# A change to a kernel

A Trainium2 kernel in raw Bass. Each change is traced through the code before it is run; then its result is given, and at the end why.

## The inputs

From the reference program:

~~~python
D_MODEL = 1024
BATCH = 1
SEQ = 512
DEPTH = 1
MIX_WIDTH = D_MODEL
MOBA_HEADS = 4
MOBA_WIDTH = MIX_WIDTH // 4
MOBA_DH = MOBA_WIDTH // MOBA_HEADS
MOBA_BLOCK = 256
MOBA_TOPK = 3
MOBA_Q_CHUNK = 16
MLSTM_HEADS = 4
MLSTM_WIDTH = MIX_WIDTH // 2
MLSTM_DV = MLSTM_WIDTH // MLSTM_HEADS
MLSTM_DQK = MLSTM_DV // 2
MLSTM_CHUNK = 64
MLSTM_CONV = 4
NSA_HEADS = 4
NSA_WIDTH = MIX_WIDTH - MOBA_WIDTH - MLSTM_WIDTH
NSA_DH = NSA_WIDTH // NSA_HEADS
NSA_CMP_LEN = 32
NSA_CMP_STRIDE = 16
NSA_CMP_HIDDEN = 256
NSA_SEL_BLOCK = 64
NSA_TOPN = 8
NSA_WINDOW = 512
NSA_Q_CHUNK = 64
D_FF = 4 * D_MODEL
NORM_EPS = 1e-6
NEG_INF = -1e30
IN_SPLITS = (
    MOBA_WIDTH, MOBA_WIDTH, MOBA_WIDTH,
    MLSTM_HEADS * MLSTM_DQK, MLSTM_HEADS * MLSTM_DQK,
    MLSTM_WIDTH, MLSTM_WIDTH,
    MLSTM_HEADS, MLSTM_HEADS,
    NSA_WIDTH,
    NSA_DH, NSA_DH, NSA_DH, NSA_DH, NSA_DH, NSA_DH,
    3 * NSA_HEADS,
)
D_IN = sum(IN_SPLITS)
kernel_name = 'hybrid_moba_mlstm_nsa_trunk'
def setup_inputs(seed: int = 0) -> dict:
    key = jax.random.key(seed)
    ks = jax.random.split(key, 14)
    f32 = jnp.float32
    def normal(k, shape, scale):
        return jax.random.normal(k, shape, f32) * scale
    qk_width = 2 * MLSTM_HEADS * MLSTM_DQK
    i_bias = normal(ks[5], (DEPTH, MLSTM_HEADS), 0.1)
    f_bias = jnp.linspace(3.0, 6.0, MLSTM_HEADS, dtype=f32)[None, :] + normal(ks[6], (DEPTH, MLSTM_HEADS), 0.1)
    return {
        'x': normal(ks[0], (BATCH, SEQ, D_MODEL), 1.0),
        'norm_g': 1.0 + normal(ks[1], (DEPTH, 4, D_MODEL), 0.02),
        'w_in': normal(ks[2], (DEPTH, D_MODEL, D_IN), D_MODEL ** -0.5),
        'mlstm_conv_w': normal(ks[3], (DEPTH, MLSTM_CONV, qk_width), MLSTM_CONV ** -0.5),
        'mlstm_conv_b': normal(ks[4], (DEPTH, qk_width), 0.02),
        'mlstm_gate_b': jnp.stack([i_bias, f_bias], axis=1),
        'nsa_cmp_pe': normal(ks[7], (DEPTH, 2, NSA_CMP_LEN, NSA_DH), 0.02),
        'nsa_cmp_w1': normal(ks[8], (DEPTH, 2, NSA_CMP_LEN * NSA_DH, NSA_CMP_HIDDEN), (NSA_CMP_LEN * NSA_DH) ** -0.5),
        'nsa_cmp_w2': normal(ks[9], (DEPTH, 2, NSA_CMP_HIDDEN, NSA_DH), NSA_CMP_HIDDEN ** -0.5),
        'head_g': 1.0 + normal(ks[10], (DEPTH, MIX_WIDTH), 0.02),
        'w_out': normal(ks[11], (DEPTH, MIX_WIDTH, D_MODEL), MIX_WIDTH ** -0.5),
        'w_mlp1': normal(ks[12], (DEPTH, D_MODEL, D_FF), D_MODEL ** -0.5),
        'w_mlp2': normal(ks[13], (DEPTH, D_FF, D_MODEL), D_FF ** -0.5),
    }
def setup_inputs(seed=0):
    import zlib
    import numpy as np
    out = dict(_drawn_inputs(seed))
    spreads = {}
    factors = {'mlstm_conv_b': 7.032, 'nsa_cmp_pe': 5.116, 'head_g': 3.844}
    for name, (base, spread) in spreads.items():
        noise = np.random.default_rng([zlib.crc32(name.encode()), seed]).standard_normal(out[name].shape)
        drawn = base * np.exp(spread * noise) if base else spread * noise
        out[name] = jnp.asarray(drawn.astype(out[name].dtype))
    for name, factor in factors.items():
        out[name] = (out[name] * factor).astype(out[name].dtype)
    return out
~~~

## The kernel

This version passes the check below. Parts that the changes do not touch are left out, as marked.

~~~python
from contextlib import ExitStack
import concourse.bass as bass
from concourse import mybir
ALU = mybir.AluOpType
ACT = mybir.ActivationFunctionType
AX = mybir.AxisListType
F32 = mybir.dt.float32
F32R = mybir.dt.float32r
BF16 = mybir.dt.bfloat16
I32 = mybir.dt.int32
P = 128
SEQ = 512
D = 1024
NT = SEQ // P
NC = D // P
DH = 64
DV = 128
# ... lines 18 to 21 left out
CMP_STRIDE, CMP_LEN, CMP_HID = 16, 32, 256
NCMP = (SEQ - CMP_LEN) // CMP_STRIDE + 1
NP_ = NCMP + 1
MQ, MK, MV, LQ, LK, LV, LO, LI, LF, NQ, KC, VC, KSL, VSL, KWN, VWN, NG, DIN = (
    0, 256, 512, 768, 1024, 1280, 1792, 2304, 2308, 2312, 2568, 2632, 2696, 2760, 2824, 2888, 2952, 2964)
BV, BS, BW, BG, BI, BF, BN = 0, 256, 320, 384, 396, 400, 404
CHUNK = 2048
RAW = 2
C_LV, C_B, C_LQ, C_LK, C_LO, C_KVS, C_NQ, C_MQ, C_MK, C_CMP, C_WO, C_MLP = 0, 2, 4, 5, 6, 8, 9, 10, 11, 12, 16, 20
FB = 4
NB = FF // P // FB
J_LV, J_B, J_CONV, J_LO, J_LI, J_LF, J_KV, J_KS, J_NQ, J_GC, J_MQ, J_MK, J_H = (
    0, 4, 8, 12, 16, 17, 18, 19, 20, 22, 23, 27, 31)
# ... lines 35 to 45 stand in the diff
CHUNK_ORDER = [*range(C_MQ), C_CMP + 2, C_CMP + 3, *range(C_MQ, C_CMP + 2), *range(C_WO, C_MLP)]
# ... lines 47 to 81 left out
SLOT = {s: n for n, s in enumerate(SLOTS)}
# ... lines 83 to 93 left out
def raw_slot(c):
# ... lines 95 to 101 stand in the diff
        cursor = [base]
        def at(name, shape, dt, offset):
            return nc.alloc_sbuf_tensor_at(name, shape, dt, offset=offset)
        def put(name, shape, dt):
            size = 2 if dt == BF16 else 4
            for d in shape[1:]:
                size *= d
            size = (size + 63) // 64 * 64
            cursor[0] += size
            return at(name, shape, dt, cursor[0] - size)
        raw = [put(f"raw{r}", [P, CHUNK], F32) for r in range(RAW)]
# ... lines 113 to 115 left out
        xT_h = put("xT_h", [P, NC, SEQ], F32R)
        xT_l = put("xT_l", [P, NC, SEQ], F32R)
# ... lines 118 to 123 left out
        xres = put("xres", [P, NT, D], F32)
        gain_a = put("gain_a", [P, D], F32)
        ident = put("ident", [P, P], F32)
        zero1 = put("zero1", [P, 1], F32)
        eps1 = put("eps1", [P, 1], F32)
        stat = put("stat", [P, 256], F32)
        o_dead = cursor[0]
        identb = put("identb", [P, P], BF16)
# ... lines 132 to 140 stand in the diff
        peT = put("peT", [P, CMP_LEN], F32)
        junkb = put("junkb", [P, DV], F32)
        wide = put("wide", [P, 48], F32)
# ... lines 144 to 149 left out
        gel = put("gel", [P, 2, 2 * NP_], F32)
        gelr = put("gelr", [P, 2, HEADS, NP_], F32)
        o_cg = cursor[0]
# ... lines 153 to 159 stand in the diff
        ring_l.append(at("ring_l3", [P, CHUNK], F32R, o_a + 8320))
        y = at("y", [P, NT, D], F32, o_a + 16512)
        o_m = o_a + 32896
        mqT = at("mqT", [P, 2, SEQ], F32, o_m)
        mkT = at("mkT", [P, 2, SEQ], F32, o_m + 4096)
        nqT = at("nqT", [P, 2, SEQ], F32, o_m + 8192)
# ... lines 166 to 168 left out
        kselT = at("kselT", [P, SEQ], F32, o_m + 12288)
        kwinT = at("kwinT", [P, SEQ], F32, o_m + 14336)
        zB = at("zB", [P, NT, BN], F32, o_m + 16384)
        hid = at("hid", [P, NT, HEADS, DV + 1], F32, o_m + 22848)
        mq_st = at("mq_st", [P, HEADS, SEQ], F32R, o_m + 22848)
        o_p = o_m + 31104
        probs = at("probs", [P, 3, SEQ], F32, o_p)
# ... lines 176 to 186 stand in the diff
        work = at("work", [P, SEQ], F32, o_p + 8192)
        ysq = at("ysq", [P, SEQ], F32, o_p + 10240)
        junk = at("junk", [P, D], F32, o_p + 8192)
# ... lines 190 to 213 left out
        ps = ctx.enter_context(nc.psum_tensor("ps", [P, 8, 512], F32))
        SS_X, SS_ML, SS_NSA, SS_MB, SS_O, SS_X1, SS_Y = 0, 4, 20, 36, 52, 56, 60
        R_X, R_ML, R_NSA, R_MB, R_O, R_X1, R_Y = 68, 72, 88, 104, 120, 124, 128
# ... lines 217 to 231 left out
        def sem(name):
# ... lines 233 to 244 stand in the diff
        nq_hi, nq_lo_ready, nk_hi, nk_lo_ready = (sem(n) for n in ("nq_hi", "nq_lo_ready", "nk_hi", "nk_lo_ready"))
# ... lines 246 to 249 left out
        stored = sem("stored")
# ... lines 251 to 262 stand in the diff
        conv_lin, conv_acc, conv_sig = sem("conv_lin"), sem("conv_acc"), sem("conv_sig")
        silu_done = sem("silu_done")
        blk_ready = sem("blk_ready")
        ks_ready, fold_ready = sem("ks_ready"), sem("fold_ready")
# ... lines 267 to 292 left out
        def reads(n):
            return (read_v if READER[n] == "v" else read_a), READER[:n + 1].count(READER[n])
# ... lines 295 to 307 left out
            return (up_done, s[1] + 1) if s[0] == "up" else (down_done, PER_STRASSEN * s[1] + 2 * (s[2] + 1))
# ... lines 309 to 314 stand in the diff
            if n == 0:
                return lo_first, len(SHARED) + 1
            return (sum_lo, SUMS.index(n) + 1) if by_sums(n) else (lo_done, SLOT0 + POOL_SLOTS.index(n) + 1)
# ... lines 318 to 336 left out
        def chunk_parts(c):
            def kn(lo, n, k0=0, kn_=NC):
                return w_in[0, k0 * P:(k0 + kn_) * P, lo:lo + n].rearrange("(k p) n -> p k n", p=P)
            if c in (C_B, C_B + 1):
                k0 = 4 * (c - C_B)
# ... lines 342 to 363 left out
        def grid(t, c):
            n = chunk_parts(c)[0]
            return t[:, 0:size(c)].rearrange("p (k n) -> p k n", n=n)
        block = ctx.enter_context(nc.Block())
        @block.sync
        def _(sp):
            def load_chunk(c):
                if c == C_CMP + 2:
                    sp.wait_ge(silu_done, 4)
                elif c == C_CMP + 3:
                    pass
                elif C_WO <= c < C_WO + RAW:
                    sp.wait_ge(cmp_used, c - C_WO + 1)
                elif c >= RAW:
                    sp.wait_ge(lo_done, split_no(c - RAW) + 1)
                    if c - RAW in SHARED and raw_slot(c) < RAW:
                        sp.wait_ge(lo_first, SHARED.index(c - RAW) + 1)
                    if c == 2:
                        sp.wait_ge(first_used, 1)
                    if c == 3:
                        sp.wait_ge(job_done, J_LV + 1)
                view = grid(raw[raw_slot(c)], c)
                parts = chunk_parts(c)[1]
                k0 = 0
                for j, ((n0, n), src) in enumerate(parts):
                    if C_CMP <= c < C_WO:
                        dst = view[DH * j:DH * j + DH, :, :]
                    elif C_WO <= c:
                        kk = src.shape[1]
                        dst = view[:, k0:k0 + kk, :]
                        k0 += kk
# ... lines 395 to 427 stand in the diff
                        p, m = divmod(h, 2)
# ... lines 429 to 439 left out
            def load_down(b):
# ... lines 441 to 446 left out
                src = w2[0, 512 * b:512 * b + 512, :].rearrange("(q f p) n -> p q f n", q=2, f=2)
# ... lines 448 to 612 left out
        def _(act):
            def high_half(c):
                act.wait_ge(raw_in[c % RAW], raw_full(c))
                if c == C_WO + 2:
                    act.wait_ge(ml_p, 2 * NT)
                if c == C_WO + 3:
                    act.wait_ge(ml_o, len(ML_UNITS))
                elif c >= 3:
                    act.wait_ge(*released(ring_previous(c)))
                n, r = size(c), ring_slot(c)
                nc.scalar.activation(ring_h[r][:, 0:n], raw[c % RAW][:, 0:n], ACT.Copy).then_inc(hi_done, 1)
# ... lines 624 to 628 left out
            def x_root(t):
                act.wait_ge(x_in[t], 16)
                nc.scalar.activation(junk[:], xres[:, t, :], ACT.Square,
                                     accum_out=stat[:, SS_X + t:SS_X + t + 1]).then_inc(x_sq, 1)
# ... lines 633 to 681 stand in the diff
                act.wait_ge(conv_acc, n + 1)
                nc.scalar.activation(sig[:, n % 2, :], qkT[:, n, :], ACT.Sigmoid).then_inc(conv_sig, 1)
# ... lines 684 to 690 left out
            act.wait_ge(*reads(J_B + NT - 1))
            nc.scalar.activation(gt[:], zB[:, :, BG:BG + 12], ACT.Sigmoid).then_inc(gates_ready, 1)
# ... lines 693 to 699 stand in the diff
            act.wait_ge(lf_step, 1)
# ... lines 701 to 732 stand in the diff
            act.wait_ge(gcol_ready, 1)
            for h in range(HEADS):
                if h == 2:
                    act.wait_ge(job_done, J_MK + 2)
# ... lines 737 to 743 stand in the diff
                for j in range(NT):
                    last = nc.scalar.activation(decay(h, slice(j, NT), j),
                                                ps[:, J_MB[h] % 8, j * P:SEQ].rearrange("p (i t) -> p i t", t=P),
                                                ACT.Exp, scale=-1.0, bias=gcol[:, j, h:h + 1])
                last.then_inc(read_a, 1)
                act.wait_ge(read_a, reads(J_MB[h])[1])
                nc.scalar.activation(zero1[:], zero1[:], ACT.Copy).then_inc(w_exp, 1)
# ... lines 751 to 768 left out
            def moba_high(n):
# ... lines 770 to 772 left out
                if kind == "k":
                    if h == 0:
                        act.wait_ge(cs_done, 1)
                        act.wait_ge(read_v, reads(J_MK + 1)[1])
                    if h == 2:
                        act.wait_ge(co_done, 2)
                    nc.scalar.activation(mk_st[p][r, m, :], mkT[r, p, :], ACT.Copy).then_inc(mk_hi, 1)
# ... lines 780 to 786 stand in the diff
                    ml_evict(u - 1)
                if u == 1:
                    act.wait_ge(gelu_arg, 1)
                    nc.scalar.activation(cg[:, 3], cg[:, 2], ACT.Exp, scale=-1.5957691216057308).then_inc(gelu_exp, 1)
                if u == 3:
                    act.wait_ge(kv_cmp, 1)
                    nc.scalar.activation(kcT[:], ps[:, 4, 0:NP_], ACT.Copy).then_inc(kc_ready, 1)
# ... lines 794 to 1012 left out
        def _(dve):
# ... lines 1014 to 1033 left out
            def rsqrt1(ss, r, root, n, squared, count, offset=-0.5 * EPS):
# ... lines 1035 to 1038 left out
                link(nc.vector.reciprocal(yv, stat[:, root:root + 1]))
# ... lines 1040 to 1113 stand in the diff
                        qkT[:, n, back:SEQ], ps[:, (J_CONV + n) % 8, 0:SEQ - back],
                        cols[:, 4 * (3 - back) + n:4 * (3 - back) + n + 1], qkT[:, n, back:SEQ], ALU.mult, ALU.add)
                    if back < 3:
                        link(ins)
                    else:
                        ins.then_inc(read_v, 1)
                dve.wait_ge(read_v, reads(J_CONV + n)[1])
# ... lines 1121 to 1129 left out
            dve.wait_ge(job_done, J_LI + 1)
            nc.vector.scalar_tensor_tensor(g_row[:, 1, :], ps[0:HEADS, J_LI % 8, :], gb[:, 0:1], g_row[:, 0, :],
                                           ALU.add, ALU.subtract).then_inc(read_v, 1)
# ... lines 1133 to 1138 stand in the diff
            dve.wait_ge(job_done, J_GC + 1)
            nc.vector.tensor_copy(m_split[:, 0, :], g_row[:, 2, :]).then_inc(m_ready, 1)
# ... lines 1141 to 1148 stand in the diff
            dve.wait_ge(job_done, J_H + 1)
            for j in range(2):
                last = nc.vector.tensor_copy(hsb[:, j, :], ps[:, CMP_BANK[j], 0:CMP_HID])
            last.then_inc(read_v, 1)
            dve.wait_ge(job_done, J_H + 2)
            nc.vector.tensor_copy(cg[:, 0], ps[:, HT_BANK, 0:4 * NP_].rearrange("p (t n) -> p t n", t=2)).then_inc(read_v, 1)
# ... lines 1155 to 1523 left out
            n0, n1, held = parts[1]
# ... lines 1525 to 1534 left out
        def _(pe):
            def mm3(o, sh, sl, mh, ml, start, stop):
                nc.tensor.matmul(o, sh, mh, start=start, stop=False)
                nc.tensor.matmul(o, sh, ml, start=False, stop=False)
                return nc.tensor.matmul(o, sl, mh, start=False, stop=stop)
            def bank_free(n):
                if n >= 8:
                    pe.wait_ge(*reads(n - 8))
            def chunk(c):
                pe.wait_ge(lo_done, split_no(c) + 1)
                if c in SHARED:
# ... lines 1546 to 1558 stand in the diff
                    nc.tensor.matmul(ps[:, 0, :], ident[:], four, start=True, stop=True)
            def first_group():
                pe.wait_ge(consts, 2)
# ... lines 1562 to 1618 stand in the diff
                    for t in range(NT):
                        if q == 0:
                            bank_free(j0 + t)
                        for k in range(4):
                            kk = 4 * q + k
                            last = mm3(ps[:, (j0 + t) % 8, 0:n], xT_h[:, kk, t * P:(t + 1) * P], xT_l[:, kk, t * P:(t + 1) * P],
                                       wh[:, k, :], wl[:, k, :], kk == 0, kk == NC - 1)
                        if q == 1:
                            last.then_inc(job_done, 1)
                        elif t == NT - 1:
                            last.then_inc(part_used, 1)
            def feature_group(j0, c):
# ... lines 1631 to 1638 stand in the diff
                    last.then_inc(job_done, 1)
            first_group()
# ... lines 1641 to 1650 stand in the diff
            pe.wait_ge(*reads(J_B + NT - 1))
            for job, b0 in ((J_LI, BI), (J_LF, BF)):
# ... lines 1653 to 1655 left out
                last.then_inc(job_done, 1)
# ... lines 1657 to 1665 left out
            def spread(h):
# ... lines 1667 to 1670 left out
                nc.tensor.matmul(ps[:, J_MB[h] % 8, :], sel[:, h, :], m_split[:, 1, :], start=False, stop=True).then_inc(job_done, 1)
# ... lines 1672 to 1676 left out
            spread(3)
# ... lines 1678 to 1683 stand in the diff
                pe.wait_ge(raw_in[raw_slot(c)], raw_full(c))
                w = grid(raw[raw_slot(c)], c)
# ... lines 1686 to 1942 left out
            def down_last():
                slots = [mlp_slot(SLOT["down", LAST, j]) for j in range(4)]
                pe.wait_ge(al_ready, 2 * LAST + FB)
                for t in range(NT):
# ... lines 1947 to 1949 left out
                    for n0, n1 in pieces:
# ... lines 1951 to 1956 left out
                        for f in range(FB):
                            wh, wl = slots[2 * e + f // 2]
# ... lines 1959 to 1969 left out
            for b in range(LAST):
# ... lines 1971 to 1974 left out
                if b < LAST - 1:
# ... lines 1976 to 1991 stand in the diff
    build(nc, *args, o)
    r = run_bass_kernel_spmd(nc, [arrays], core_ids=[0])
    return r.results[0]["out_0"]
~~~

## The check

Each version is built for the chip and then run in the instruction-level simulator with its race detector on. The run must end, and the outputs must be finite and agree with the reference within bounds. A version can fail by a data race, a semaphore race, a deadlock, NaN or inf, wrong values, a read of memory that it has not written, or a refusal by the build. The simulator fills memory that was never written with NaN and refuses most reads of bytes that still belong to an earlier tile.

## Change 1, to the kernel above

~~~diff
--- before.py
+++ after.py
@@ -35,11 +35,11 @@
 J_MB = (25, 26, 29, 30)
 NJOB = 33
 HT_BANK = 4
-PARAM_BANK = 3
-X_BANK = [4, 2, 6, 6]
+G_BANK = 3
+X_BANK = [6, 4, 6, 4]
 X_ORDER = [1, 2, 3, 0]
 ROW_BANK = 3
-READER = "vvvv" "vvvv" "vvvv" "aaaa" "v" "v" "a" "a" "aa" "a" "aa" "aa" "vv" "aa" "vv"
+READER = "vvvv" "vvvv" "vvvv" "aaaa" "v" "v" "v" "v" "vv" "a" "vv" "aa" "vv" "aa" "vv"
 K_ORDER = [2, 3, 4, 5, 6, 7, 0, 1]
 PAIRS = [("sel", 0), ("sel", 1), ("win", 0), ("win", 1), ("moba", 0), ("moba", 1)]
 SHARED = ()
@@ -95,7 +95,7 @@
     return {C_CMP + 2: 2, C_CMP + 3: 3}.get(c, c % RAW)
 def split_no(c):
     return c if c < C_CMP else c - (C_WO - C_CMP)
-def build(nc, x, norm_g, w_in, conv_w, conv_b, gate_b, cmp_pe, cmp_w1, cmp_w2, head_g, w_out, w1, w2, out):
+def build(nc, x, norm_g, w_in, gate_b, cmp_w1, cmp_w2, w_out, w1, w2, x_turned, col_params, pe_turned, out):
     ctx = ExitStack()
     with ctx:
         base = (nc.sbuf_base + 63) // 64 * 64
@@ -132,9 +132,7 @@
         mask_s = put("mask_s", [P, P], BF16)
         mask_c = put("mask_c", [P, NT, 2, NP_], BF16)
         vis = put("vis", [P, NT], F32)
-        rows = put("rows", [28, P], F32)
         cols = put("cols", [P, 28], F32)
-        pe_rows = put("pe_rows", [CMP_LEN, P], F32)
         gb = put("gb", [HEADS, 2], F32)
         w2k = put("w2k", [P, 2, 2, DH], F32)
         w2v = put("w2v", [P, 2, DH], F32)
@@ -153,7 +151,7 @@
         cg = put("cg", [P, 4, 2, 2 * NP_], F32)
         hsb = at("hsb", [P, 2, CMP_HID], F32, o_cg)
         sel = at("sel", [HEADS, HEADS, P], F32R, o_cg)
-        o_a = cursor[0]
+        cursor[0] = o_a = max(cursor[0], o_dead + 8192)
         lv1 = at("lv1", [P, NT, HEADS, DV + 1], F32, o_a)
         qkT = at("qkT", [P, 4, SEQ], F32, o_a + 8320)
         ring_h.append(at("ring_h3", [P, CHUNK], F32R, o_a))
@@ -176,11 +174,8 @@
         probsT = at("probsT", [P, 3, SEQ], F32, o_p + 6144)
         sig = at("sig", [P, 2, SEQ], F32, o_p)
         oT = at("oT", [P, SEQ], F32, o_p + 6144)
-        g_rows = at("g_rows", [NC, P], F32, o_p)
-        g_cols = at("g_cols", [P, NC], F32, o_p + 512)
-        ones_sq = at("ones_sq", [P, P], F32, o_p + 1024)
-        rstd_diag = at("rstd_diag", [P, 2, P], F32, o_p + 1536)
-        x_row = at("x_row", [P, P], F32, o_p + 2560)
+        x_land = at("x_land", [P, NC + NT * D], F32, o_a + 16512)
+        x_row = at("x_row", [P, SEQ], F32, o_a + 16512 + 3072)
         xf = at("xf", [P, NC, P], F32, o_m + 4096)
         blk = at("blk", [P, CMP_LEN, NP_], F32, o_p + 8192)
         raw += [at("raw2", [P, CHUNK], F32, o_p), at("raw3", [P, CHUNK], F32, o_m + 22848)]
@@ -233,12 +228,12 @@
             return ctx.enter_context(nc.semaphore(name))
         x_in = [sem(f"x_in{t}") for t in range(NT)]
         small_in = sem("small_in")
-        gain0_in, g_cols_t, g_cols_ready, ones_set = sem("gain0_in"), sem("g_cols_t"), sem("g_cols_ready"), sem("ones_set")
-        first_t, first_used, xf_ready = sem("first_t"), sem("first_used"), sem("xf_ready")
-        diag_ready, row_done, xn_ready, x_scaled = sem("diag_ready"), sem("row_done"), sem("xn_ready"), sem("x_scaled")
-        x1_half, row1_done, x_row_ready = sem("x1_half"), sem("row1_done"), sem("x_row_ready")
-        x1_gained, held_set = sem("x1_gained"), sem("held_set")
-        lv_half = [sem("lv_half0"), sem("lv_half1")]
+        params_in, gain_set, row_done, x_row_ready, conv_row = (
+            sem(n) for n in ("params_in", "gain_set", "row_done", "x_row_ready", "conv_row"))
+        first_half, first_used, xf_ready = sem("first_half"), sem("first_used"), sem("xf_ready")
+        x_land_in = [sem(f"x_land_in{t}") for t in range(NT)]
+        x_scaled, held_set = sem("x_scaled"), sem("held_set")
+        lv_k, lv_half = [sem("lv_k0"), sem("lv_k1")], sem("lv_half")
         hi_first, x_rstd = sem("hi_first"), sem("x_rstd")
         gain1_in, gain2_in, gain3_in = sem("gain1_in"), sem("gain2_in"), sem("gain3_in")
         raw_in = [sem(f"raw_in{r}") for r in range(RAW + 2)]
@@ -251,12 +246,9 @@
         consts = sem("consts")
         hi_done, lo_done = sem("hi_done"), sem("lo_done")
         part_used, cmp_used = sem("part_used"), sem("cmp_used")
-        x_sq, hn_ready, xt_done, xh_ready, xl_ready = (sem(n) for n in
-                                                      ("x_sq", "hn_ready", "xt_done", "xh_ready", "xl_ready"))
+        x_sq, xh_ready, xl_ready = sem("x_sq"), sem("xh_ready"), sem("xl_ready")
         lo_first = sem("lo_first")
         eps_set, root_done = sem("eps_set"), sem("root_done")
-        params_t = sem("params_t")
-        params_ready = sem("params_ready")
         job_done = sem("job_done")
         read_v, read_a = sem("read_v"), sem("read_a")
         chain = sem("chain")
@@ -309,6 +301,10 @@
         def slot(ring, n):
             return ring[[1, 2, 0, 3][n // 2 % 4]][:, 1024 * (n % 2):1024 * (n % 2) + 1024].rearrange(
                 "p (k n) -> p k n", k=8 if SLOTS[n][0] == "up" else 2)
+        gain_cols = x_land[:, 0:NC]
+        def x_tile(t, k0=0, k1=NC):
+            n0 = NC + D * t
+            return x_land[:, n0 + P * k0:n0 + P * k1].rearrange("p (c q) -> p c q", q=P)
         def squares_of(q):
             return ps[:, up_bank(2 * q):up_bank(2 * q) + 2, :].rearrange("p b (a t) -> p (b a) t", a=2)
         def slot_low(n):
@@ -395,33 +391,35 @@
                     else:
                         dst = view[:, :, n0:n0 + n]
                     sp.dma_start(dst, src).then_inc(raw_in[raw_slot(c)], 16)
-            def load_lv(q, half):
+            def load_lv(q, k0, k1, done):
                 view, src = grid(raw[q], C_LV + q), chunk_parts(C_LV + q)[1][0][1]
-                k = slice(2 * half, 2 * half + 2)
-                sp.dma_start(view[:, k, :], src[:, k, :]).then_inc(raw_in[q] if half else lv_half[q], 16)
+                sp.dma_start(view[:, k0:k1, :], src[:, k0:k1, :]).then_inc(done, 16)
+            def load_turned(n0, n1, done):
+                sp.dma_start(x_land[:, n0:n1], x_turned[:, n0:n1]).then_inc(done, 16)
             def load_x(t):
                 sp.dma_start(xres[:, t, :], x[0, t * P:(t + 1) * P, :]).then_inc(x_in[t], 16)
-            load_x(0)
-            load_lv(0, 0)
-            load_lv(0, 1)
-            load_x(1)
-            load_lv(1, 0)
-            load_lv(1, 1)
-            load_x(2)
-            load_x(3)
-            sp.dma_start(rows[0:16, :], conv_w[0].rearrange("k (c p) -> (k c) p", p=P)).then_inc(small_in, 16)
-            sp.dma_start(rows[16:20, :], conv_b[0].rearrange("(c p) -> c p", p=P)).then_inc(small_in, 16)
-            sp.dma_start(rows[20:28, :], head_g[0].rearrange("(c p) -> c p", p=P)).then_inc(small_in, 16)
-            sp.dma_start(pe_rows[:].rearrange("l (j d) -> l j d", j=2), cmp_pe[0].rearrange("j l d -> l j d")).then_inc(small_in, 16)
+            load_turned(0, NC + D // 2, first_half)
+            load_lv(0, 0, 1, lv_k[0])
+            load_lv(0, 1, 2, lv_k[1])
+            load_lv(0, 2, 4, raw_in[0])
+            load_turned(NC + D // 2, NC + D, x_land_in[0])
+            load_lv(1, 0, 2, lv_half)
+            load_turned(NC + D, NC + 2 * D, x_land_in[1])
+            load_lv(1, 2, 4, raw_in[1])
+            load_turned(NC + 2 * D, NC + 3 * D, x_land_in[2])
+            load_turned(NC + 3 * D, NC + 4 * D, x_land_in[3])
+            load_chunk(2)
+            for t in range(NT):
+                load_x(t)
+            sp.dma_start(cols[:], col_params).then_inc(params_in, 16)
+            sp.dma_start(peT[:], pe_turned).then_inc(params_in, 16)
             with nc.allow_non_contiguous_dma(reason="eight gate biases"):
-                sp.dma_start(gb[:], gate_b[0].rearrange("j h -> h j")).then_inc(small_in, 16)
-            load_chunk(2)
+                sp.dma_start(gb[:], gate_b[0].rearrange("j h -> h j")).then_inc(params_in, 16)
             for s in range(2):
                 sp.dma_start(w2k[:, :, s, :], cmp_w2[0, 0].rearrange("(t p) d -> p t d", p=P)).then_inc(small_in, 16)
             sp.dma_start(w2v[:], cmp_w2[0, 1].rearrange("(t p) d -> p t d", p=P)).then_inc(small_in, 16)
             for c in CHUNK_ORDER[3:]:
                 if c == C_WO:
-                    sp.wait_ge(hn_ready, NT - 2)
                     sp.dma_start(gain_a[:], norm_g[0, 1:2, :].to_broadcast([P, D])).then_inc(gain1_in, 16)
                 if c == C_WO + 2:
                     for h in range(HEADS):
@@ -633,49 +631,43 @@
                 act.wait_ge(x_sq, t + 1)
                 root(SS_X + t, ROOT + t)
             def lv_high(q, half):
-                act.wait_ge(raw_in[q] if half else lv_half[q], 16)
+                if half:
+                    act.wait_ge(raw_in[q], 16)
+                elif q:
+                    act.wait_ge(lv_half, 16)
+                else:
+                    act.wait_ge(lv_k[0], 16)
+                    act.wait_ge(lv_k[1], 16)
                 n = slice(1024 * half, 1024 * half + 1024)
                 nc.scalar.activation(ring_h[q][:, n], raw[q][:, n], ACT.Copy).then_inc(hi_done if half else hi_first, 1)
-            def x_scale(t):
-                act.wait_ge(x_rstd, t + 1)
-                nc.scalar.activation(y[:, t, :], xres[:, t, :], ACT.Copy, scale=stat[:, R_X + t:R_X + t + 1]).then_inc(hn_ready, 1)
-            def x_diag(t):
-                act.wait_ge(x_rstd, t + 1)
-                nc.scalar.activation(rstd_diag[:, t, :], ident[:], ACT.Copy, scale=stat[:, R_X + t:R_X + t + 1]).then_inc(diag_ready, 1)
             def x_high(t):
                 for b in range(2):
-                    if t:
-                        act.wait_ge(x_scaled, 2 * X_ORDER.index(t) + b + 1)
-                    else:
-                        act.wait_ge(xn_ready, b + 1)
+                    act.wait_ge(x_scaled, 2 * X_ORDER.index(t) + b + 1)
                     nc.scalar.activation(xT_h[:, 4 * b:4 * b + 4, t * P:(t + 1) * P],
                                          ps[:, X_BANK[t] + b, :].rearrange("p (c q) -> p c q", c=4),
                                          ACT.Copy).then_inc(xh_ready, 1)
-            act.dma_start(g_rows[:], norm_g[0, 0, :].rearrange("(c p) -> c p", p=P)).then_inc(gain0_in, 16)
-            x_root(0)
+            act.wait_ge(first_half, 16)
+            for k in range(4):
+                nc.scalar.activation(xf[:, k, :], x_tile(0)[:, k, :], ACT.Copy, scale=gain_cols[:, k:k + 1]).then_inc(xf_ready, 1)
+                if k == 0:
+                    nc.scalar.activation(ps[:, G_BANK, 0:NC], gain_cols, ACT.Copy).then_inc(gain_set, 1)
             lv_high(0, 0)
             lv_high(0, 1)
-            act.wait_ge(consts, 2)
-            x_diag(0)
-            x_root(1)
             lv_high(1, 0)
-            x_diag(1)
+            x_high(1)
             lv_high(1, 1)
-            x_high(1)
-            x_root(2)
-            x_scale(2)
-            x_root(3)
             x_high(2)
-            x_scale(3)
-            high_half(2)
             x_high(3)
             x_high(0)
+            high_half(2)
+            for t in range(NT):
+                x_root(t)
             for c in (3, 4, 5, 6):
                 high_half(c)
             def conv_linear(n):
-                act.wait_ge(job_done, J_CONV + n + 1)
+                act.wait_ge(conv_row, n + 1)
                 if n == 0:
-                    act.wait_ge(params_ready, 1)
+                    act.wait_ge(params_in, 48)
                 nc.scalar.activation(qkT[:, n, :], ps[:, (J_CONV + n) % 8, :], ACT.Identity,
                                      scale=cols[:, 12 + n:13 + n], bias=cols[:, 16 + n:17 + n]).then_inc(conv_lin, 1)
             def conv_sigmoid(n):
@@ -693,7 +685,9 @@
             high_half(8)
             for t in range(NT):
                 act.wait_ge(job_done, J_LO + t + 1)
-                nc.scalar.activation(y[:, t, 256:768], ps[:, (J_LO + t) % 8, :], ACT.Sigmoid).then_inc(read_a, 1)
+                act.wait_ge(x_rstd, t + 1)
+                nc.scalar.activation(y[:, t, 256:768], ps[:, (J_LO + t) % 8, :], ACT.Sigmoid,
+                                     scale=stat[:, R_X + t:R_X + t + 1]).then_inc(read_a, 1)
             high_half(9)
             act.wait_ge(job_done, J_LF + 1)
             nc.scalar.activation(g_row[:, 0, :], ps[0:HEADS, J_LF % 8, :], ACT.Abs, bias=gb[:, 1:2]).then_inc(lf_step, 1)
@@ -701,32 +695,17 @@
             nc.scalar.activation(g_row[:, 0, :], g_row[:, 0, :], ACT.Exp, scale=-1.0).then_inc(lf_step, 1)
             act.wait_ge(lf_step, 2)
             nc.scalar.activation(g_row[:, 0, :], g_row[:, 0, :], ACT.Ln, bias=1.0).then_inc(lf_ready, 1)
-            act.wait_ge(job_done, J_KV + 1)
-            act.wait_ge(params_ready, 2)
             nc.scalar.activation(blk[:, :, NCMP], peT[:], ACT.Copy).then_inc(blk_ready, 1)
-            for a in range(2):
-                src = ps[:, J_KV % 8, :].rearrange("p (n b) -> p b n", b=16)[:, :, a:a + NCMP]
-                last = nc.scalar.activation(blk[:, 16 * a:16 * a + 16, 0:NCMP], src, ACT.Copy)
-                last.then_inc(read_a if a else blk_ready, 1)
-            act.wait_ge(job_done, J_KS + 1)
-            nc.scalar.activation(kselT[0:DH, :], ps[0:DH, J_KS % 8, :], ACT.Copy).then_inc(ks_ready, 1)
-            nc.scalar.activation(kwinT[DH:P, :], ps[DH:P, J_KS % 8, :], ACT.Copy).then_inc(read_a, 1)
             act.wait_ge(ks_ready, 1)
             act.dma_start(kselT[DH:P, :], kselT[0:DH, :]).then_inc(dup_in, 16)
-            act.wait_ge(read_a, reads(J_KS)[1])
+            act.wait_ge(*reads(J_KS))
             act.dma_start(kwinT[0:DH, :], kwinT[DH:P, :]).then_inc(dup_in, 16)
             high_half(10)
-            for p in range(2):
-                act.wait_ge(job_done, J_NQ + p + 1)
-                nc.scalar.activation(nqT[:, p, :], ps[:, (J_NQ + p) % 8, :], ACT.Copy, scale=DH ** -0.5).then_inc(read_a, 1)
             act.wait_ge(job_done, J_GC + 1)
             nc.scalar.activation(gcol[:].rearrange("p t h -> p (t h)"), ps[:, J_GC % 8, 0:16], ACT.Copy).then_inc(gcol_ready, 1)
             nc.scalar.activation(emc[:].rearrange("p t h -> p (t h)"), ps[:, J_GC % 8, 16:32], ACT.Exp,
                                  scale=-1.0).then_inc(read_a, 1)
             high_half(11)
-            for p in range(2):
-                act.wait_ge(job_done, J_MQ + p + 1)
-                nc.scalar.activation(mqT[:, p, :], ps[:, (J_MQ + p) % 8, :], ACT.Copy, scale=DH ** -0.5).then_inc(read_a, 1)
             def nq_high(h):
                 r = half_rows(h % 2)
                 nc.scalar.activation(nq_st[r, h, :], nqT[r, h // 2, :], ACT.Copy).then_inc(nq_hi, 1)
@@ -737,7 +716,7 @@
                     act.wait_ge(dup_in, 32)
                     for k, keys_ in enumerate((kselT, kwinT)):
                         nc.scalar.activation(nk_st[:, k, :], keys_[:], ACT.Copy).then_inc(nk_hi, 1)
-                    act.wait_ge(read_a, reads(J_NQ + 1)[1])
+                    act.wait_ge(*reads(J_NQ + 1))
                     nq_high(0)
                     nq_high(1)
                 act.wait_ge(job_done, J_MB[h] + 1)
@@ -780,7 +759,7 @@
                 else:
                     act.wait_ge(ml_y, h + 1)
                     if h == 0:
-                        act.wait_ge(read_a, reads(J_MQ + 1)[1])
+                        act.wait_ge(*reads(J_MQ + 1))
                     nc.scalar.activation(mq_st[r, h, :], mqT[r, p, :], ACT.Copy).then_inc(mq_hi, 1)
             for u in range(len(ML_UNITS)):
                 if u >= 1:
@@ -1040,74 +1019,55 @@
                 link(nc.vector.tensor_scalar(a, v, yv, yv, ALU.mult, ALU.mult))
                 return nc.vector.tensor_scalar(yv, a, 1.5, yv, ALU.add, ALU.mult)
             nc.vector.memset(eps1[:], EPS).then_inc(eps_set, 1)
-            nc.vector.memset(ones_sq[:], 1.0).then_inc(ones_set, 1)
             link(nc.vector.memset(lv1[:, :, :, DV:DV + 1], 1.0))
-            def gain_cols(b):
-                return g_cols[:, 4 * b:4 * b + 4].rearrange("p (c o) -> p c o", o=1).to_broadcast([P, 4, P])
             def x_bank(t, b):
                 return ps[:, X_BANK[t] + b, :].rearrange("p (c q) -> p c q", c=4)
+            def held_gain(b):
+                return ps[:, G_BANK, 4 * b:4 * b + 4].rearrange("p (c o) -> p c o", o=1).to_broadcast([P, 4, P])
             def normalise(t):
                 rsqrt1(SS_X + t, R_X + t, ROOT + t, t + 1, x_sq, t + 1).then_inc(x_rstd, 1)
                 dve.wait_ge(x_rstd, t + 1)
             def x_gain(t):
-                dve.wait_ge(xt_done, t - 1)
+                dve.wait_ge(x_land_in[t], 16)
                 for b in range(2):
-                    nc.vector.tensor_tensor(x_bank(t, b), x_bank(t, b), gain_cols(b), ALU.mult).then_inc(x_scaled, 1)
+                    nc.vector.tensor_tensor(x_bank(t, b), x_tile(t, 4 * b, 4 * b + 4), held_gain(b), ALU.mult).then_inc(x_scaled, 1)
             def x_low(t):
                 for b in range(2):
                     dve.wait_ge(xh_ready, 2 * X_ORDER.index(t) + b + 1)
                     nc.vector.tensor_tensor(xT_l[:, 4 * b:4 * b + 4, t * P:(t + 1) * P], x_bank(t, b),
                                             xT_h[:, 4 * b:4 * b + 4, t * P:(t + 1) * P].bitcast(F32),
                                             ALU.subtract).then_inc(xl_ready, 1)
-            dve.wait_ge(g_cols_t, 1)
-            nc.vector.tensor_copy(g_cols[:], ps[:, 1, 0:NC]).then_inc(g_cols_ready, 1)
-            dve.wait_ge(g_cols_ready, 1)
-            for b in range(2):
-                dve.wait_ge(first_t, b + 1)
-                nc.vector.tensor_tensor(xf[:, 4 * b:4 * b + 4, :], x_bank(0, b), gain_cols(b), ALU.mult).then_inc(xf_ready, 1)
-            normalise(0)
-            normalise(1)
-            for b in range(2):
-                dve.wait_ge(x1_half, b + 1)
-                nc.vector.tensor_tensor(x_bank(1, b), x_bank(1, b), gain_cols(b), ALU.mult).then_inc(x1_gained, 1)
-            dve.wait_ge(row1_done, 1)
-            nc.vector.tensor_copy(x_row[:], ps[:, 1, 0:P]).then_inc(x_row_ready, 1)
-            dve.wait_ge(x_row_ready, 1)
-            for b in range(2):
-                dve.wait_ge(x1_gained, b + 1)
-                nc.vector.tensor_tensor(x_bank(1, b), x_bank(1, b),
-                                        x_row[:].rearrange("p (o q) -> p o q", o=1).to_broadcast([P, 4, P]), ALU.mult
-                                        ).then_inc(x_scaled, 1)
-            x_low(1)
-            normalise(2)
-            x_gain(2)
-            x_low(2)
-            normalise(3)
-            dve.wait_ge(row_done, 1)
-            row = ps[:, ROW_BANK, 0:P].rearrange("p (o q) -> p o q", o=1).to_broadcast([P, 4, P])
-            for b in range(2):
-                nc.vector.tensor_tensor(x_bank(0, b), xf[:, 4 * b:4 * b + 4, :], row, ALU.mult).then_inc(xn_ready, 1)
-            x_gain(3)
-            x_low(3)
-            x_low(0)
+            dve.wait_ge(gain_set, 1)
+            dve.wait_ge(x_land_in[0], 16)
+            nc.vector.tensor_tensor(xf[:, 4:8, :], x_tile(0, 4, 8), held_gain(1), ALU.mult).then_inc(xf_ready, 1)
+            for t in X_ORDER:
+                if t == 0:
+                    dve.wait_ge(first_half, 16)
+                x_gain(t)
+                x_low(t)
+            for t in range(NT):
+                normalise(t)
+            def by_token(t):
+                return stat[:, R_X + t:R_X + t + 1]
             for t in range(NT):
                 dve.wait_ge(job_done, J_LV + t + 1)
                 held = ps[:, (J_LV + t) % 8, :].rearrange("p (h d) -> p h d", h=HEADS)
-                if t == 0:
-                    nc.vector.tensor_scalar(lv1[:, 0, :, 0:DV], held, stat[:, R_X:R_X + 1], None, ALU.mult).then_inc(read_v, 1)
-                else:
-                    nc.vector.tensor_copy(lv1[:, t, :, 0:DV], held).then_inc(read_v, 1)
+                nc.vector.tensor_scalar(lv1[:, t, :, 0:DV], held, by_token(t), None, ALU.mult).then_inc(read_v, 1)
             for t in range(NT):
                 dve.wait_ge(job_done, J_B + t + 1)
-                nc.vector.tensor_copy(zB[:, t, :], ps[:, (J_B + t) % 8, 0:BN]).then_inc(read_v, 1)
-            dve.wait_ge(params_t, 1)
-            nc.vector.tensor_copy(cols[:], ps[:, PARAM_BANK, 0:28]).then_inc(params_ready, 1)
-            nc.vector.tensor_copy(peT[:], ps[:, PARAM_BANK, 64:96]).then_inc(params_ready, 1)
+                nc.vector.tensor_scalar(zB[:, t, :], ps[:, (J_B + t) % 8, 0:BN], by_token(t), None, ALU.mult).then_inc(read_v, 1)
+            dve.wait_ge(row_done, 1)
+            nc.vector.tensor_copy(x_row[:], ps[:, G_BANK, :]).then_inc(x_row_ready, 1)
+            dve.wait_ge(x_row_ready, 1)
+            dve.wait_ge(params_in, 48)
             def silu(n):
                 dve.wait_ge(conv_sig, n + 1)
                 nc.vector.scalar_tensor_tensor(qkT[:, n, :], qkT[:, n, :], 1.0 if n < 2 else DH ** -0.5,
                                                sig[:, n % 2, :], ALU.mult, ALU.mult).then_inc(silu_done, 1)
             for n in range(4):
+                dve.wait_ge(job_done, J_CONV + n + 1)
+                held = ps[:, (J_CONV + n) % 8, :]
+                nc.vector.tensor_tensor(held, held, x_row[:], ALU.mult).then_inc(conv_row, 1)
                 dve.wait_ge(conv_lin, n + 1)
                 for back in (1, 2, 3):
                     ins = nc.vector.scalar_tensor_tensor(
@@ -1133,6 +1093,19 @@
             dve.wait_ge(read_v, reads(J_LI)[1])
             link(nc.vector.tensor_tensor_scan(g_row[:, 2, :], g_row[:, 1, :], g_row[:, 1, :], 0.0, ALU.max, ALU.max))
             nc.vector.tensor_tensor(g_row[:, 0, :], g_row[:, 0, :], g_row[:, 2, :], ALU.add).then_inc(read_v, 1)
+            dve.wait_ge(job_done, J_KV + 1)
+            for a in range(2):
+                each = (ps[:, J_KV % 8, :], x_row[:])
+                src, row = (r.rearrange("p (n b) -> p b n", b=16)[:, :, a:a + NCMP] for r in each)
+                last = nc.vector.tensor_tensor(blk[:, 16 * a:16 * a + 16, 0:NCMP], src, row, ALU.mult)
+                last.then_inc(read_v if a else blk_ready, 1)
+            dve.wait_ge(job_done, J_KS + 1)
+            nc.vector.tensor_tensor(kselT[0:DH, :], ps[0:DH, J_KS % 8, :], x_row[0:DH, :], ALU.mult).then_inc(ks_ready, 1)
+            nc.vector.tensor_tensor(kwinT[DH:P, :], ps[DH:P, J_KS % 8, :], x_row[DH:P, :], ALU.mult).then_inc(read_v, 1)
+            for p in range(2):
+                dve.wait_ge(job_done, J_NQ + p + 1)
+                nc.vector.scalar_tensor_tensor(nqT[:, p, :], ps[:, (J_NQ + p) % 8, :], DH ** -0.5, x_row[:],
+                                               ALU.mult, ALU.mult).then_inc(read_v, 1)
             dve.wait_ge(consts, 2)
             nc.vector.tensor_reduce(fold[:], ident[:].rearrange("p (g n) -> p n g", n=NP_), AX.X, ALU.add
                                     ).then_inc(fold_ready, 1)
@@ -1141,8 +1114,12 @@
             dve.wait_ge(m_ready, 1)
             nc.vector.tensor_tensor(m_split[:, 1, :], g_row[:, 2, :], m_split[:, 0, :].bitcast(F32), ALU.subtract).then_inc(m_ready, 1)
             for p in range(2):
+                dve.wait_ge(job_done, J_MQ + p + 1)
+                nc.vector.scalar_tensor_tensor(mqT[:, p, :], ps[:, (J_MQ + p) % 8, :], DH ** -0.5, x_row[:],
+                                               ALU.mult, ALU.mult).then_inc(read_v, 1)
+            for p in range(2):
                 dve.wait_ge(job_done, J_MK + p + 1)
-                nc.vector.tensor_copy(mkT[:, p, :], ps[:, (J_MK + p) % 8, :]).then_inc(read_v, 1)
+                nc.vector.tensor_tensor(mkT[:, p, :], ps[:, (J_MK + p) % 8, :], x_row[:], ALU.mult).then_inc(read_v, 1)
             for k, keys_ in enumerate((kselT, kwinT)):
                 dve.wait_ge(nk_hi, k + 1)
                 nc.vector.tensor_tensor(nk_lo[:, k, :], keys_[:], nk_st[:, k, :].bitcast(F32), ALU.subtract).then_inc(nk_lo_ready, 1)
@@ -1546,13 +1523,6 @@
                     pe.wait_ge(lo_first, SHARED.index(c) + 1)
                 r = ring_slot(c)
                 return grid(ring_h[r], c), grid(ring_l[r], c)
-            def x_transposes(t):
-                pe.wait_ge(hn_ready, t - 1)
-                if t == 3:
-                    pe.wait_ge(xl_ready, 2 * X_ORDER.index(2) + 2)
-                for c in range(NC):
-                    last = nc.tensor.transpose(ps[:, X_BANK[t] + c // 4, (c % 4) * P:(c % 4) * P + P], y[:, t, c * P:(c + 1) * P], ident[:])
-                last.then_inc(xt_done, 1)
             def warm(n):
                 four = ident[:].rearrange("p (o q) -> p o q", o=1).to_broadcast([P, 4, P])
                 for _ in range(n):
@@ -1562,57 +1532,32 @@
                 warm(1)
                 for _ in range(3):
                     nc.tensor.transpose(ps[:, 0, 0:P], ident[:], ident[:])
-                pe.wait_ge(gain0_in, 16)
-                nc.tensor.transpose(ps[:, 1, 0:NC], g_rows[:], ident[0:NC, 0:NC]).then_inc(g_cols_t, 1)
-                pe.wait_ge(x_in[0], 16)
-                for b in range(2):
-                    for c in range(4):
-                        k = 4 * b + c
-                        last = nc.tensor.transpose(ps[:, X_BANK[0] + b, c * P:c * P + P], xres[:, 0, k * P:(k + 1) * P], ident[:])
-                    last.then_inc(first_t, 1)
-                for q in range(2):
-                    pe.wait_ge(xf_ready, q + 1)
-                    w = grid(raw[q], C_LV + q)
+                for k in range(NC):
+                    q, kk = divmod(k, 4)
+                    pe.wait_ge(xf_ready, min(k, 4) + 1)
+                    if k < 2:
+                        pe.wait_ge(lv_k[k], 16)
+                    if k == 4:
+                        pe.wait_ge(lv_half, 16)
+                    if kk == 2:
+                        pe.wait_ge(raw_in[q], 16)
+                    last = nc.tensor.matmul(ps[:, J_LV % 8, :], xf[:, k, :], grid(raw[q], C_LV + q)[:, kk, :],
+                                            start=(k == 0), stop=(k == NC - 1))
+                    if kk == 3:
+                        last.then_inc(job_done if q else first_used, 1)
+                for t, q in ((1, 0), (2, 0), (1, 1), (2, 1), (3, 0), (3, 1)):
+                    if t == 3 and q == 0:
+                        pe.wait_ge(x_scaled, 2 * NT)
+                    pe.wait_ge(xl_ready, 2 * X_ORDER.index(t) + q + 1)
+                    wh, wl = chunk(C_LV + q)
                     for k in range(4):
-                        if k == 0:
-                            pe.wait_ge(lv_half[q], 16)
-                        if k == 2:
-                            pe.wait_ge(raw_in[q], 16)
-                        if k == 1 and q == 1:
-                            pe.wait_ge(ones_set, 1)
-                            pe.wait_ge(diag_ready, 2)
-                            nc.tensor.matmul(ps[:, 1, 0:P], ones_sq[:], rstd_diag[:, 1, :], start=True, stop=True).then_inc(row1_done, 1)
-                        last = nc.tensor.matmul(ps[:, J_LV % 8, :], xf[:, 4 * q + k, :], w[:, k, :], start=(q == 0 and k == 0),
-                                                stop=(q == 1 and k == 3))
-                    last.then_inc(job_done if q else first_used, 1)
-                    if q == 0:
-                        pe.wait_ge(x_in[1], 16)
-                        for b in range(2):
-                            for c in range(4):
-                                k = 4 * b + c
-                                last = nc.tensor.transpose(ps[:, X_BANK[1] + b, c * P:c * P + P], xres[:, 1, k * P:(k + 1) * P], ident[:])
-                            last.then_inc(x1_half, 1)
-                for t in range(1, NT):
-                    for q in range(2):
-                        pe.wait_ge(xl_ready, 2 * X_ORDER.index(t) + q + 1)
-                        wh, wl = chunk(C_LV + q)
-                        for k in range(4):
-                            if q == 1 and k == 1 and t == 1:
-                                x_transposes(2)
-                            kk = 4 * q + k
-                            last = mm3(ps[:, (J_LV + t) % 8, :], xT_h[:, kk, t * P:(t + 1) * P], xT_l[:, kk, t * P:(t + 1) * P],
-                                       wh[:, k, :], wl[:, k, :], kk == 0, kk == NC - 1)
-                        if q == 1:
-                            last.then_inc(job_done, 1)
-                        elif t == NT - 1:
-                            last.then_inc(part_used, 1)
-                        if q == 0 and t == 2:
-                            x_transposes(3)
-                        if q == 0 and t == 1:
-                            pe.wait_ge(ones_set, 1)
-                            pe.wait_ge(diag_ready, 1)
-                            pe.wait_ge(xl_ready, 2)
-                            nc.tensor.matmul(ps[:, ROW_BANK, 0:P], ones_sq[:], rstd_diag[:, 0, :], start=True, stop=True).then_inc(row_done, 1)
+                        kk = 4 * q + k
+                        last = mm3(ps[:, (J_LV + t) % 8, :], xT_h[:, kk, t * P:(t + 1) * P], xT_l[:, kk, t * P:(t + 1) * P],
+                                   wh[:, k, :], wl[:, k, :], kk == 0, kk == NC - 1)
+                    if q == 1:
+                        last.then_inc(job_done, 1)
+                    elif t == NT - 1:
+                        last.then_inc(part_used, 1)
             def token_group(j0, c0, n):
                 for q in range(2):
                     wh, wl = chunk(c0 + q)
@@ -1631,8 +1576,8 @@
                 wh, wl = chunk(c)
                 for j in range(2):
                     bank_free(j0 + j)
-                    if j0 + j == J_CONV + PARAM_BANK:
-                        pe.wait_ge(params_ready, 2)
+                    if j0 + j == J_CONV + G_BANK:
+                        pe.wait_ge(x_row_ready, 1)
                     for k in range(NC):
                         last = mm3(ps[:, (j0 + j) % 8, :], wh[:, k, j * P:(j + 1) * P], wl[:, k, j * P:(j + 1) * P],
                                    xT_h[:, k, :], xT_l[:, k, :], k == 0, k == NC - 1)
@@ -1641,10 +1586,12 @@
             pe.wait_ge(xl_ready, 2 * NT)
             token_group(J_B, C_B, BN)
             pe.wait_ge(consts, 13)
-            pe.wait_ge(small_in, 16 * 8)
-            pe.wait_ge(*reads(J_LV + PARAM_BANK))
-            nc.tensor.transpose(ps[:, PARAM_BANK, 0:28], rows[:], ident[0:28, 0:28])
-            nc.tensor.transpose(ps[:, PARAM_BANK, 64:96], pe_rows[:], ident[0:32, 0:32]).then_inc(params_t, 1)
+            pe.wait_ge(*reads(J_LV + G_BANK))
+            for t in range(NT):
+                pe.wait_ge(x_rstd, t + 1)
+                last = nc.tensor.transpose(ps[:, G_BANK, t * P:(t + 1) * P],
+                                           stat[:, R_X + t:R_X + t + 1].to_broadcast([P, P]), ident[:])
+            last.then_inc(row_done, 1)
             feature_group(J_CONV, C_LQ)
             feature_group(J_CONV + 2, C_LK)
             token_group(J_LO, C_LO, 512)
@@ -1678,6 +1625,7 @@
             pe.wait_ge(*reads(J_MQ))
             pe.wait_ge(*reads(J_MQ + 1))
             pe.wait_ge(blk_ready, 2)
+            pe.wait_ge(small_in, 16 * 3)
             pe.wait_ge(*reads(J_KV))
             for q in range(4):
                 c = C_CMP + q
@@ -1976,16 +1924,25 @@
                     for f in range(4 * b + 6, 4 * b + 10):
                         up(f)
             down_last()
-_INS = ["x", "norm_g", "w_in", "mlstm_conv_w", "mlstm_conv_b", "mlstm_gate_b", "nsa_cmp_pe", "nsa_cmp_w1",
-        "nsa_cmp_w2", "head_g", "w_out", "w_mlp1", "w_mlp2"]
+_INS = ["x", "norm_g", "w_in", "mlstm_gate_b", "nsa_cmp_w1", "nsa_cmp_w2", "w_out", "w_mlp1", "w_mlp2"]
+def turned(inputs):
+    import numpy as np
+    def by_columns(a):
+        return np.asarray(a).reshape(-1, P).T
+    tiles = np.asarray(inputs["x"]).reshape(NT, P, NC, P).transpose(3, 0, 2, 1).reshape(P, NT * D)
+    pe = np.asarray(inputs["nsa_cmp_pe"])[0].transpose(0, 2, 1).reshape(P, CMP_LEN)
+    return {"x_turned": np.concatenate([by_columns(inputs["norm_g"][0, 0]), tiles], axis=1),
+            "col_params": np.concatenate([by_columns(inputs[n]) for n in ("mlstm_conv_w", "mlstm_conv_b", "head_g")], axis=1),
+            "pe_turned": pe}
 def kernel(**inputs):
     import numpy as np
     import concourse.bacc as bacc
     from concourse.bass_utils import run_bass_kernel_spmd
     nc = bacc.Bacc("TRN2", target_bir_lowering=False, num_devices=1)
     arrays, args = {}, []
-    for name in _INS:
-        a = np.ascontiguousarray(inputs[name])
+    given = {name: inputs[name] for name in _INS} | turned(inputs)
+    for name, value in given.items():
+        a = np.ascontiguousarray(value)
         arrays[f"in_{name}"] = a
         args.append(nc.dram_tensor(f"in_{name}", a.shape, mybir.dt.from_np(a.dtype), kind="ExternalInput").ap())
     o = nc.dram_tensor("out_0", (1, SEQ, D), F32, kind="ExternalOutput").ap()
~~~

### Trace

1. Hunks in order.
- Constants: `G_BANK = 3`, `X_BANK = [6, 4, 6, 4]`. `READER` jobs 18 to 21, 23 and 24 move to "v".
- `build` takes `x_turned`, `col_params` and `pe_turned`.
- `rows` and `pe_rows` go. `o_a` gets a floor.
- `x_land` is new at o_a+16512, and `x_row` becomes [P, 512] at o_a+19584.
- Semaphores: `params_in`, `gain_set`, `conv_row`, `first_half`, `x_land_in[t]`, `lv_k[0..1]`, one `lv_half`; older ones go.
- Sync: new load order, and the `hn_ready` wait goes.
- ACT: four `xf` products, the gain into PSUM bank 3, roots later, scaled `LO`, several evictions removed.
- DVE: gain multiply from `x_land`, late `normalise`, evictions by `x_row`.
- PE: transposes gone, `LV` order (1,0),(2,0),(1,1),(2,1),(3,0),(3,1), and an rstd transpose into bank 3.
- Host: `turned`, new argument list.

2. Host layouts. The x reshape (t, q, c, p) transposed by (3,0,2,1) gives (p, t, c, q), which is what `x_tile` reads. `by_columns` of the conv weights gives column 4k+c, matching `4 * (3 - back) + n`; bias is at 16 to 19 and `head_g` at 20 to 27. `pe` gives partition 64j+d, column l. The dict order, nine names and then three, matches `build`. Closed.

3. Bytes. `x_land` has 8 + 4096 floats, 16416 bytes, so it ends at o_a+32928, 32 bytes past o_m and over `mqT[:, 0, 0:8]`. Is `mqT` written too early? DVE writes it after `J_MQ`, long after its own `x_gain(3)`, whose `x_scaled` ACT awaited before the `xh_ready` that DVE awaits. Closed.
`x_row` spans y bytes 3072 to 5120, that is `y[:, 0, 768:]` and `y[:, 1, 0:256]`. The sigmoid writes columns 256:768, bytes 1024 to 3072 and 5120 to 7168 for t=0 and 1, so the two are disjoint. ACT's y writes follow its wait for `x_scaled` 8 in `x_high(0)`. The later writers of the other y columns are left out.

4. X banks. Order 1, 2, 3, 0 uses banks 4/5, 6/7, 4/5, 6/7. `x_gain(3)` rewrites bank 4 after `x_low(1)`, which awaited both `xh_ready` counts, so ACT has read. `x_low` b=0 reads bank 4 while ACT may read bank 5: different banks. PE first writes bank 4 in `token_group(J_B)` after `xl_ready` 8. Closed.

5. Bank 3. ACT writes the gain and DVE reads it after `gain_set`. PE's (3,0) matmul waits `x_scaled` 2*NT = 8, after every `held_gain` read. The rstd transposes wait for `reads(J_LV + G_BANK)`, then `x_rstd` 1 to 4. The conv job on bank 3 is J_CONV+3 = 11, and it waits for `x_row_ready`. The transpose of `stat` broadcast along free gives out[m, q] = rstd[q], the row needed. Closed.

6. `read_v` counting. DVE increments in the order LV 4, B 4, conv 4, LI, LF, KV (a=1), KS, NQ 2, MQ 2, MK 2, H 2. The string has v at 0-11, 16-21, 23, 24, 27, 28, 31 and 32. They agree. ACT's are 12-15, 22, 25, 26, 29 and 30. Closed.

7. Removed `small_in` increments. Three remain (two `w2k`, one `w2v`) and the printed wait is 16*3. `params_in` has three DMAs and its waits are 48, the full sum. `blk_ready` now comes from ACT once and DVE once, but the printed wait is 2, the full sum. Closed.

8. Deadlock at the start. `load_chunk(2)` waits for `first_used`, which PE gives after q=0, kk=3. That needs `first_half`, `lv_k` and `raw_in[0]`, all issued earlier. DVE's `normalise` needs `x_root`, whose `load_x` follows chunk 2. `high_half(2)` precedes `x_root` and needs only chunk 2. No cycle.

9. Conv loop. DVE gives `conv_row` n+1 and then waits `conv_lin` n+1; ACT's `conv_linear(n)` waits `conv_row`. Whether `silu(n)` sits before the next `conv_row`, against an ACT `conv_linear(n+1)` issued ahead of `conv_sigmoid(n)`, is decided by left-out lines. The in-place multiply has one PSUM input and one SBUF input, which the Trainium skill's PSUM page allows (at most one tensor input from PSUM).

10. `xf` and `xf_ready`. ACT writes `xf[:, k, :]` for k = 0, 1, 2, 3, each with `.then_inc(xf_ready, 1)`. After k=0 it issues the bank 3 copy with `gain_set`. DVE runs `dve.wait_ge(gain_set, 1)`, `dve.wait_ge(x_land_in[0], 16)`, writes `xf[:, 4:8, :]` and also does `.then_inc(xf_ready, 1)`. PE waits `xf_ready, min(k, 4) + 1`: 1, 2, 3, 4, 5, 5, 5, 5.
Can DVE's increment stand in for one of ACT's? k=0 needs 1: DVE comes after `gain_set`, so ACT's first is the only candidate. k=1 needs 2: the candidates are ACT k=1 and DVE. DVE's conditions are ACT's second instruction and a DMA that waits for nothing on ACT.

11. Is there a hidden order? `load_turned(NC + D // 2, NC + D, x_land_in[0])` is issued by sync after the three `load_lv(0, ...)` DMAs. The DMA page of the Trainium skill says completion is not FIFO per issuing engine, and only the full count of a DMA's own semaphore orders it. No semaphore runs from ACT k=1, 2 or 3 to DVE before its `xf` product. With ACT k=0 and DVE done, the value is 2 while `xf[:, 1, :]` may be unwritten, and PE would read it. The same holds for waits 3 and 4. Only wait 5 is a full sum.
On the likely timing, the x half lands well after ACT's four short products, so values would come out right; the order is still not enforced.

12. Other new semaphores. `lv_k[0]` and `lv_k[1]` are separate, `x_land_in` is per tile, `x_scaled` comes from DVE only, `conv_row` from DVE only. `raw_in[0]` reaches 16 before chunk 2, which is gated by `first_used` and `lo_done`. None has the fault of step 10.

13. Weighing. Layouts, banks and counts close on printed lines, and so do the lifetimes except `x_row`'s, whose later writers of y are left out (step 3). The one unsound place is `xf_ready`, raised by two unordered engines while PE waits on the partial counts 2, 3 and 4. It is a semaphore race first, with a possible read of `xf` against its ACT write as consequence, met in the first group. The conv order in step 9 stays open. The forecast is a semaphore race on `xf_ready`, with a pass left possible if the detector judges only the order actually run.

Verdict before the run: it fails with a semaphore race (chance of passing: 35 in 100).

### Result

The version failed with a semaphore race.

~~~text
SemaphoreRace: DVE (I-1717) increments semaphore 112:xf_ready from 4 to 5 and is not ordered after PE (I-3192)'s wait for it >= 2, which can be met by Activation (I-639) (incremented it to 2) and also by this update: on hardware the wait may pass after either.
~~~

## Trying a fix

Step 10 found it: the message's DVE update from 4 to 5 is the `xf[:, 4:8, :]` increment, and PE's wait for at least 2 is the one at `k` = 1. A separate semaphore for DVE keeps both producers concurrent.

~~~diff
--- before.py
+++ after.py
@@ -232,4 +232,5 @@
             sem(n) for n in ("params_in", "gain_set", "row_done", "x_row_ready", "conv_row"))
         first_half, first_used, xf_ready = sem("first_half"), sem("first_used"), sem("xf_ready")
+        xf_rest = sem("xf_rest")
         x_land_in = [sem(f"x_land_in{t}") for t in range(NT)]
         x_scaled, held_set = sem("x_scaled"), sem("held_set")
@@ -1040,5 +1041,5 @@
             dve.wait_ge(gain_set, 1)
             dve.wait_ge(x_land_in[0], 16)
-            nc.vector.tensor_tensor(xf[:, 4:8, :], x_tile(0, 4, 8), held_gain(1), ALU.mult).then_inc(xf_ready, 1)
+            nc.vector.tensor_tensor(xf[:, 4:8, :], x_tile(0, 4, 8), held_gain(1), ALU.mult).then_inc(xf_rest, 1)
             for t in X_ORDER:
                 if t == 0:
@@ -1535,5 +1536,5 @@
                 for k in range(NC):
                     q, kk = divmod(k, 4)
-                    pe.wait_ge(xf_ready, min(k, 4) + 1)
+                    pe.wait_ge(*((xf_ready, k + 1) if k < 4 else (xf_rest, 1)))
                     if k < 2:
                         pe.wait_ge(lv_k[k], 16)
~~~

`xf_ready` now has ACT as its only source, so counts 1 to 4 name its four products in order, and `xf_rest` reaches 1 only by DVE. PE takes both before the products they cover, and no cycle is added. One more semaphore is allocated, which should fit. The main risk is a fault that the first one hid, such as the conv order that step 9 leaves open or a lifetime resting on left-out lines. Chance of passing: 77 in 100.

The patched version passed the check.

The pass confirms that splitting the count removes the reported race, and that the check accepts the rest of the version, including the conv order which the forecast left open; the patched version was not run on a chip. The patch cures the fault and adds no wait between the two producers; it costs one more semaphore. A DVE wait for `xf_ready` 4 before its product would also order it, but would hold DVE behind Activation's four products.

## Why change 1 failed

The deciding rule comes from the message: a wait must not be meetable by an update ordered neither after it nor after the increments it counts. Before the change DVE alone raised `xf_ready`, so its counts came in program order.

On a chip the early increment could let PE read `xf[:, 1, :]` unwritten. That harm is possible, was not run, and needs the DMA to land unusually early.

The trace in hindsight. The forecast was right. Step 10 decided it, by listing who can raise `xf_ready` at each value PE waits for, and step 11 closed the one hidden order that might have saved it. The message names the first wait that step 10 found open, and the order in which the increments came fits step 11's remark on the likely timing. The doubt in step 13, that the detector might judge "only the order actually run", is settled: it does not. Step 9 rested on left-out lines; the message does not speak of the conv order, and the patched version shows only that the check accepts it.

To carry over. When part of a producer's work moves to a second engine that raises the same semaphore, check every partial count waited on. Such a wait is safe if every increment that it does not count is ordered after it, or behind the increments that the wait is meant for, as PE's wait for 1 is here; a wait for the full sum is safe too.
